# A change to a kernel

A Trainium2 kernel in raw Bass. Each change is traced through the code before it is run; then its result is given, and at the end why.

## The inputs

From the reference program:

~~~python
D_MODEL = 1024
BATCH = 1
SEQ = 512
DEPTH = 2
N_MIXERS = 2
N_HGRN_LAYERS = (DEPTH + 1) // 2
N_DSA_LAYERS = DEPTH // 2
HGRN_EXPAND = 128
HGRN_HEADS = D_MODEL // HGRN_EXPAND
HGRN_DK = HGRN_EXPAND
HGRN_DV = D_MODEL // HGRN_HEADS
HGRN_CHUNK = 32
ATT_HEADS = 16
ATT_HEAD_DIM = D_MODEL // ATT_HEADS
ATT_KV_HEADS = 2
ATT_GROUP = ATT_HEADS // ATT_KV_HEADS
IDX_HEADS = 8
IDX_HEAD_DIM = 64
TOPK_MAX = 256
Q_BLOCK = 128
DSA_SPLITS = (ATT_HEADS * ATT_HEAD_DIM, ATT_KV_HEADS * ATT_HEAD_DIM, ATT_KV_HEADS * ATT_HEAD_DIM,
              IDX_HEADS * IDX_HEAD_DIM, IDX_HEAD_DIM, IDX_HEADS)
DSA_IN_WIDTH = sum(DSA_SPLITS)
REL_BUCKETS = 32
REL_MAX_DIST = 128
D_FF = 2816
CONV_WIDTH = 3
EPS = 1e-6
NEG_BIG = -1e30
TINY = 1e-30
N_MIXERS_2 = 3
GRID_W = 64
N_HEADS = 16
HEAD_DIM = D_MODEL // N_HEADS
N_KV_HEADS = 4
ROPE_THETA = 10000.0
HY_ORDER = 2
HY_EMB_DIM = 33
HY_FILTER_WIDTH = 64
HY_FAST_DECAY = 0.3
HY_SLOW_DECAY = 1.5
HY_TARGET = 1e-2
S5_GROUP = 16
def setup_inputs(seed=0):
    out = dict(first_inputs(seed))
    for name, value in second_inputs(seed + 1).items():
        if name != "x":
            out[name + "_2"] = value
    return out
def setup_inputs(seed=0):
    import zlib
    import numpy as np
    out = dict(_drawn_inputs(seed))
    spreads = {}
    factors = {'rel_bias': 4.501,
     'ffn_conv_b': 3.834,
     'norm1_g_2': 4.652,
     'norm2_g_2': 6.547,
     'final_g_2': 2.957,
     'attn_q_gain_2': 8.0,
     'attn_k_gain_2': 8.0,
     'hy_conv_b_2': 4.749,
     'hy_f_b1_2': 4.105,
     'hy_f_b2_2': 3.017,
     'hy_f_freq_2': 8.0,
     'ffn_conv_b_2': 8.0}
    for name, (base, spread) in spreads.items():
        noise = np.random.default_rng([zlib.crc32(name.encode()), seed]).standard_normal(out[name].shape)
        drawn = base * np.exp(spread * noise) if base else spread * noise
        out[name] = __import__('jax').numpy.asarray(drawn.astype(out[name].dtype))
    for name, factor in factors.items():
        out[name] = (out[name] * factor).astype(out[name].dtype)
    return out
~~~

## The kernel

This version passes the check below. Parts that the changes do not touch are left out, as marked.

~~~python
import math
from contextlib import ExitStack
import numpy as np
import concourse.bass as bass
from concourse import mybir
F = mybir.dt.float32
R = mybir.dt.float32r
ALU = mybir.AluOpType
ACTF = mybir.ActivationFunctionType
AX_X = mybir.AxisListType.X
MUL, ADD, SUB = ALU.mult, ALU.add, ALU.subtract
L = 512
D = 1024
NT = D // 128
# ... lines 15 to 27 left out
STAT, OTHER, OB, HB = 7, 3, 3, 7
# ... lines 29 to 33 left out
UNITS = {"dsa": [(j, tt, 128 * (tt + 1)) for j in range(8) for tt in range(4)],
         "attn": [(j, tt, L) for j in range(8) for tt in range(4)]}
ALAG = 3
TBANK = (4, 7)
def logit_bank(u, e):
    return 2 * (u % 2) + e
# ... lines 40 to 46 left out
ADA = {0: (0, 0, 6), 1: (0, 6, 6), 2: (1, 0, 12)}
# ... lines 48 to 55 left out
    at = 0
# ... lines 57 to 66 left out
def shape_constants():
# ... lines 68 to 84 left out
    inv = (f32(1.0) / (f32(10000.0) ** (np.arange(n_freq, dtype=f32) / f32(n_freq)))).astype(f32)
    pos = np.arange(L)
    ang = np.concatenate([(pos // 64).astype(f32)[:, None] * inv, (pos % 64).astype(f32)[:, None] * inv], axis=1)
# ... lines 88 to 93 stand in the diff
    perm[i, i + 1] = 1.0
    c["perm"] = perm
    order = np.concatenate([np.arange(0, L, 2), np.arange(1, L, 2)])
# ... lines 97 to 115 left out
    def then_inc(self, sem, by):
        return self
# ... lines 118 to 122 left out
    def wait_ge(self, sem, value):
        if self.e is not None and self.seen.get(sem, 0) < value:
            self.seen[sem] = value
            self.e.wait_ge(sem, value)
    @property
    def matmul(self):
        return self.e.matmul if self.e else nothing
# ... lines 130 to 133 left out
    def activation(self):
        return self.e.activation if self.e else nothing
# ... lines 136 to 142 left out
    def tensor_tensor(self):
        return self.e.tensor_tensor if self.e else nothing
    @property
    def tensor_scalar(self):
        return self.e.tensor_scalar if self.e else nothing
    @property
    def scalar_tensor_tensor(self):
        return self.e.scalar_tensor_tensor if self.e else nothing
# ... lines 151 to 157 left out
    def reciprocal(self):
        return self.e.reciprocal if self.e else nothing
# ... lines 160 to 169 left out
    def memset(self):
        return self.e.memset if self.e else nothing
# ... lines 172 to 178 left out
    def mark(self, name, *events, by=1):
        self.total[name] = self.total.get(name, 0) + by
        for event in events:
            self.value[event] = (name, self.total[name])
        self.newest[name.split("_")[0]] = (name, self.total[name])
        return (self.handles[name] if self.handles else None), by
    def end(self, engine, stage):
        self.value["end", stage, engine] = self.newest[engine]
    def at(self, *event):
        if self.counted is None:
            return None, 0
        name, value = self.counted[event]
        return self.handles[name], value
# ... lines 192 to 197 left out
        placed, at = [], 0
# ... lines 199 to 262 left out
def build(nc, A, out):
    ctx = ExitStack()
    with ctx:
        names = [0]
# ... lines 267 to 273 stand in the diff
        wh = [sb([128, CW], R) for _ in range(NW)]
        wl = [sb([128, CW], R) for _ in range(NW)]
        vec = sb([128, NVEC])
        ident, ones = sb([128, 128]), sb([128, 128])
        quad = sb([128, 4, L])
# ... lines 279 to 284 stand in the diff
        cact = sb([128, 8])
# ... lines 286 to 291 left out
        with ExitStack() as st:
            H = Memory()
# ... lines 294 to 305 left out
        with ExitStack() as st:
            S = Memory()
# ... lines 308 to 324 left out
        with ExitStack() as st:
            T = Memory()
            T.q = sb([128, 8, L], stack=st)
# ... lines 328 to 334 stand in the diff
            T.PT = [sb([128, 4, L], stack=st), quad]
            T.mx, T.nm, T.sm, T.rs = (sb([128, 8], stack=st) for _ in range(4))
# ... lines 337 to 348 left out
        def v(name, i=0, n=1):
            a, m = VEC[name]
            assert i + n <= m
            return vec[:, a + i:a + i + n]
# ... lines 353 to 392 left out
        mark, at = signals.mark, signals.at
        def pe_program(pe):
            mark, at, end = signals.mark, signals.at, signals.end
            freed = [None] * 8
            def wait_bank(b):
                for event in freed[b] or ():
                    pe.wait_ge(*at(*event))
# ... lines 400 to 412 left out
            def project(sem, key, banks, done, then, tile=None, ready=None, rows=None, cols=(0, 1)):
                it = items[key]
                a, b = w_views(it)
                tile = tile or (lambda k: (hh[:, k, :], hl[:, k, :]))
                rows = rows or range(it["kt"])
                wait_weights(key)
                if rows[0] == 0:
                    for j in cols:
                        wait_bank(banks[j])
                for k in rows:
                    for event in ready(k):
                        pe.wait_ge(*at(*event))
                    for j in cols:
                        bk = banks[j]
                        c = slice(128 * j, 128 * j + 128)
                        last = k == it["kt"] - 1
                        m = product(ps[bk][:, :], [((a[:, k, c], b[:, k, c]), tile(k))], k == 0, last)
                        if last:
                            m.then_inc(*mark(sem, done[j], *([("used", key)] if j == 1 else [])))
                            freed[bk] = then[j]
# ... lines 433 to 441 left out
            def sums(bank, squares, first, last):
                for tt in range(4):
# ... lines 444 to 461 stand in the diff
                            wait_bank((STAT, OTHER)[i])
                        pe.wait_ge(*at("sq", r, i, j))
                        sums((STAT, OTHER)[i], (ht if i else sq)[j % 2], j == 0, j == NT - 1).then_inc(
                            *mark("pe_stat", ("sq_used", r, i, j), *([("stat", r, i)] if j == NT - 1 else [])))
# ... lines 466 to 472 stand in the diff
                        project(sem, keys[n], banks[n % 2], names, then, tile=tile, ready=ready, cols=(1,))
                    else:
                        project(sem, keys[n], banks[n % 2], names, then, tile=tile, ready=ready)
# ... lines 476 to 504 left out
            def hgrn():
# ... lines 506 to 550 left out
                def values(h):
                    i, hc = h % 2, slice(128 * h, 128 * h + 128)
                    wait_bank(OB)
                    for c in range(4):
                        for tt in range(4):
                            pe.wait_ge(*at("i", c, tt))
                    pe.wait_ge(*at("collect", h, 7))
                    pe.wait_ge(*at("collect", h, 8))
                    for s in range(2):
                        pe.matmul(ps[OB][:, 256:512], H.I[:, s, hc], H.SO[:, 256 * s:256 * s + 256], start=s == 0, stop=False, **kw)
                    pe.matmul(ps[OB][:, 128:256], H.I[:, 0, hc], H.SO[:, 512:640], start=False, stop=False, **kw)
                    pe.matmul(ps[OB][:, 384:512], H.I[:, 2, hc], H.SO[:, 640:768], start=False, stop=False, **kw).then_inc(
                        *mark("pe_hgrn", ("far_used", h)))
                    pe.wait_ge(*at("collect", h, 6))
                    pe.wait_ge(*at("collect", h, None))
                    for tt in range(4):
                        c = slice(128 * tt, 128 * tt + 128)
                        m = pe.matmul(ps[OB][:, c], H.I[:, tt, hc], H.S[i][:, c], start=False, stop=tt == 3, **kw)
                    m.then_inc(*mark("pe_hgrn", ("o_mm", h)))
                    freed[OB] = [("o", h)]
                def head_sums(h):
# ... lines 572 to 579 stand in the diff
                for h in range(8):
                    for i, n in enumerate(ORDER):
                        if h < 7 and i < NT:
# ... lines 583 to 587 left out
                        if i == 6 and h:
# ... lines 589 to 597 stand in the diff
                ready = lambda k: [("h", stage, k, "hi"), ("h", stage, k, "lo")]
                done, turns = [0], [0]
# ... lines 600 to 639 left out
            def attend(stage, logits, value, M):
# ... lines 641 to 653 left out
                def values(j):
                    b = OBANK[j % 2]
                    if j >= 2:
                        for part in ("hi", "lo"):
                            pe.wait_ge(*at("h", f"{stage}_o", j - 2, part))
                    else:
                        wait_bank(b)
                    for tt in range(4):
                        for e in range(2):
                            pe.wait_ge(*at("pt", stage, 4 * j + tt, e))
                    for s in range(4):
                        q0 = 128 * s if stage == "dsa" else 0
                        for e in range(2):
                            m = pe.matmul(ps[b][64 * e:64 * e + 64, q0:L], value(j, s), M.PT[e][:, s, q0:L], start=s == 0, stop=s == 3,
# ... lines 668 to 680 stand in the diff
                ready = lambda k: [("h", "dsa", k, "hi"), ("h", "dsa", k, "lo")]
                for c in range(2):
                    project("pe_dsa", ("dsa", "ix", c), (0, 1) if c else (2, 3), [("qi_mm", 2 * c + i) for i in range(2)],
# ... lines 684 to 740 left out
                residual("pe_dsa", 5, [("dsa", "out", j) for j in range(4)], ((2, 3), (4, 5)),
# ... lines 742 to 751 stand in the diff
                def rotate_middle(n):
                    b1, b2 = ((4, 5), (6, 7))[n % 2]
                    wait_bank(b1)
# ... lines 755 to 785 stand in the diff
                for g in range(2):
                    project("pe_attn", ("attn", "kk", g), (0, 1) if g else (2, 3), [("rot_mm", 2 * g + i) for i in range(2)],
# ... lines 788 to 817 left out
            def hyena():
# ... lines 819 to 928 left out
                residual("pe_hy", 14, [("hy", "out", j) for j in range(4)], ((2, 3), (4, 5)),
# ... lines 930 to 936 stand in the diff
# ... lines 937 to 962 left out
        def act_program(act):
# ... lines 964 to 967 left out
            def split(number):
# ... lines 969 to 975 left out
                elif it["before"] is not None:
                    act.wait_ge(*at("used", by_number[it["before"]]["key"]))
# ... lines 978 to 986 stand in the diff
                    t = ht[j % 2]
# ... lines 988 to 990 left out
                    else:
                        act.wait_ge(*at("t", stage, j))
                        m = act.activation(hh[:, j, :], t[:, :], ACTF.Identity, bias=mod[:, shift + j:shift + j + 1])
                    m.then_inc(*mark("act_h", ("h", stage, j, "hi")))
# ... lines 995 to 1001 stand in the diff
                    act.activation(warm[:, :], eps[:, :], ACTF.Sqrt).then_inc(*mark("act_stat"))
                for i in ((0, 1) if gain else (0,)):
                    g = v("final_norm", j) if i else 1.0
                    act.wait_ge(*at("x", r, j))
                    dst = (ht if i else sq)[j % 2]
# ... lines 1007 to 1009 left out
            def residual(r, keys, stats=True, gain=False):
                for n in range(4):
                    if stats:
                        squares(r, 2 * n, gain)
                        squares(r, 2 * n + 1, gain)
                    if n < 3 or not stats:
                        ahead(keys[n])
# ... lines 1017 to 1031 left out
            def hgrn():
# ... lines 1033 to 1047 left out
                def head_inputs(h):
# ... lines 1049 to 1057 left out
                    act.copy(H.Q[i][:, :], ps[1][:, :]).then_inc(*mark("act_hgrn", ("q", h)))
                    act.wait_ge(*at("lb", 5))
# ... lines 1060 to 1066 stand in the diff
                        act.wait_ge(*at("far_used", h - 1))
                    dst, src = (H.SO[:, 0:512], slice(0, 512)) if n == 8 else (H.SO[:, 512:768], slice(0, 256))
                    act.copy(dst, ps[level_bank(h, n)][:, src]).then_inc(*mark("act_hgrn", ("collect", h, n)))
                head_inputs(0)
                ahead(("hgrn", "fq", 0))
                for h in range(8):
                    for i in range(len(ORDER)):
                        if h < 7 and i == 7:
# ... lines 1075 to 1080 stand in the diff
                    act.wait_ge(*at("o_mm", h))
                    if h >= 2:
                        act.wait_ge(*at("o2_sum", h - 2))
# ... lines 1084 to 1086 left out
                    else:
                        act.wait_ge(*at("h", "hgrn", 6 + h, "lo"))
# ... lines 1089 to 1099 stand in the diff
                if n not in ADA:
                    return
                layer, b0, blocks = ADA[n]
# ... lines 1103 to 1177 left out
            def dsa(before):
# ... lines 1179 to 1222 left out
                def soften(u, e):
                    j, tt, keys = UNITS["dsa"][u]
                    if tt == 0 and e == 0 and j < 7:
                        load_bias(j + 1)
                    P, c = S.P[2 * (u % 4) + e][:, 0:keys], 2 * (u % 4) + e
                    act.wait_ge(*at("max", "dsa", u))
                    act.activation(P, P, ACTF.Exp, bias=S.nm[:, c:c + 1], scale=1.0, accum_out=S.sm[:, c:c + 1]).then_inc(
                        *mark("act_dsa", ("exp", "dsa", u, e)))
                attend("dsa", S, soften)
# ... lines 1232 to 1238 stand in the diff
                shifted("attn", 0, ("ffn1", "down", len(GROUPS) - 1, 3))
            def attention(before):
                fence(before)
                waiting = []
                def rotate(n, b, gain):
# ... lines 1244 to 1247 left out
                    act.activation(T.qg[i][:, :], ps[b][:, :], ACTF.Copy, scale=gain).then_inc(*mark("act_attn", ("rot_g", n)))
                    if n >= 2:
                        act.wait_ge(*at("rot_sum", n - 2))
# ... lines 1251 to 1257 stand in the diff
                for g in range(2):
# ... lines 1259 to 1264 left out
                for c in range(4):
                    turn([4 + 2 * c, 5 + 2 * c], (0, 1) if c % 2 else (2, 3), v("q_gain"))
# ... lines 1267 to 1275 stand in the diff
                end("act", "attn")
            def hyena(before):
# ... lines 1278 to 1359 left out
                for j in range(8):
# ... lines 1361 to 1365 left out
                    act.activation(hh[:, j, :], Y.u[:, j, :], ACTF.Copy).then_inc(*mark("act_h", ("h", "hy_o", j, "hi")))
# ... lines 1367 to 1380 stand in the diff
            hgrn()
            normalise("ffn0", 1, 1, ("hgrn", "out", 3))
# ... lines 1383 to 1396 left out
        def dve_program(dve):
# ... lines 1398 to 1401 left out
            def step(*name):
                return mark("dve_step", name)
# ... lines 1404 to 1413 left out
                    split_low(after)
# ... lines 1415 to 1423 stand in the diff
                    if j < NT:
# ... lines 1425 to 1431 stand in the diff
                        t, high = ht[k % 2], hh[:, k, :].bitcast(F)
# ... lines 1433 to 1438 left out
                            within()
# ... lines 1440 to 1446 stand in the diff
                dve.wait_ge(*at("mod", 2 if layer else 1))
                dve.tensor_scalar(g1c[:, :], mod[:, base + 8:base + 16], 1.0, None, ADD).then_inc(*step("g1", stage, 0))
# ... lines 1449 to 1452 left out
            def residual(r, banks, keys, scale=None, stats=True):
                for n in range(4):
                    for i in range(2):
                        j, b = 2 * n + i, banks[n % 2][i]
                        dve.wait_ge(*at("res", r, j))
                        dve.wait_ge(*at("x", r - 1, j))
                        if scale is None:
                            m = dve.tensor_tensor(x[:, j, :], x[:, j, :], ps[b][:, :], ADD)
                        else:
                            m = dve.scalar_tensor_tensor(x[:, j, :], ps[b][:, :], mod[:, scale + j:scale + j + 1], x[:, j, :], MUL, ADD)
                        m.then_inc(*mark("dve_x", ("x", r, j)))
                    if n < 3 or not stats:
                        ahead(keys[n])
# ... lines 1466 to 1472 left out
                    dve.tensor_copy(x[:, j, :], ps[j % 4][:, :]).then_inc(*mark("dve_x", ("x", 0, j)))
                split_low(0)
            def hgrn():
# ... lines 1476 to 1530 left out
                def head_output(h):
# ... lines 1532 to 1534 left out
                    dve.tensor_tensor(H.M[:, h, :], H.M[:, h, :], ht[i][:, :], MUL).then_inc(*mark("dve_hgrn", ("m_o", h)))
                    dve.wait_ge(*at("m_o", h))
# ... lines 1537 to 1543 stand in the diff
                    dve.tensor_scalar(H.P[i][:, :], H.P[i][:, :], lbt[:, 3, h:h + 1], lbt[:, 2, h:h + 1], MUL, ADD).then_inc(
# ... lines 1545 to 1547 left out
                    for k, n in enumerate(ORDER):
# ... lines 1549 to 1554 left out
                        if k == 4:
# ... lines 1556 to 1567 stand in the diff
                stage = f"ffn{n}"
                convs0, convs1, offset = conv_weights(n)
                r0, slot = FFN_R[n], 0
                scale = None if n < 2 else scale_of(stage)
# ... lines 1572 to 1630 left out
                if n in ADA:
                    layer, b0, blocks = ADA[n]
                    c0, width = 4 * b0, 4 * blocks
# ... lines 1634 to 1637 left out
            def attend(stage, M, soften):
                units = UNITS[stage]
                n, sem = len(units), f"dve_{stage}"
# ... lines 1641 to 1652 stand in the diff
                        dve.wait_ge(*at("turned", stage, u, 1))
                        if j:
                            dve.wait_ge(*at("value", stage, j - 1))
                        dve.tensor_copy(M.PT[1][:, 0:keys // 128, 128 * tt:128 * tt + 128],
# ... lines 1657 to 1662 stand in the diff
# ... lines 1663 to 1716 left out
            def end_and_modulated():
# ... lines 1718 to 1720 left out
                dve.tensor_tensor(g1c[:, :], g1c[:, :], v("norm1", 0, 8), MUL).then_inc(*step("g1", "attn", 1))
# ... lines 1722 to 1728 stand in the diff
                dve.wait_ge(*at("mean", "half"))
                dve.tensor_tensor(two, two, one, MUL).then_inc(*mark("dve_stat", ("mean", "attn")))
                dve.wait_ge(*at("rms", "attn"))
                dve.reciprocal(two, two).then_inc(*step("second"))
# ... lines 1733 to 1749 stand in the diff
                            dve.wait_ge(*at(name))
                    if n >= 2:
                        dve.wait_ge(*at("rot", n - 2))
# ... lines 1753 to 1769 stand in the diff
# ... lines 1770 to 1773 left out
                        ahead(("attn", "v"))
# ... lines 1775 to 1787 stand in the diff
            def hyena(before):
# ... lines 1789 to 1874 left out
                    dve.tensor_tensor(dst[:, 2, :], e[:, 0:256], ps[bB][:, 0:256], SUB).then_inc(*step(name, "cos", i, ft))
# ... lines 1876 to 1945 left out
                    dve.tensor_tensor(hl[:, j, :], Y.u[:, j, :], hh[:, j, :].bitcast(F), SUB).then_inc(*mark("dve_h", ("h", "hy_o", j, "lo")))
# ... lines 1947 to 1949 left out
                dve.wait_ge(*at("h", "hy_o", 6, "hi"))
                dve.tensor_tensor(hl[:, 6, :], Y.u[:, 6, :], hh[:, 6, :].bitcast(F), SUB).then_inc(*mark("dve_h", ("h", "hy_o", 6, "lo")))
# ... lines 1952 to 1962 stand in the diff
# ... lines 1963 to 1982 left out
        def pool_program(pool):
# ... lines 1984 to 1987 left out
            def low(dst, src, high, sem, name):
                pool.wait_ge(*at(*name, "hi"))
                pool.tensor_tensor(dst, src, high.bitcast(F), SUB).then_inc(*mark(sem, (*name, "lo")))
# ... lines 1991 to 1996 stand in the diff
# ... lines 1997 to 2067 left out
        def sp_program(sp):
# ... lines 2069 to 2108 left out
            load("cadd", S.cadd[:, :], A["c_cadd"])
# ... lines 2110 to 2116 stand in the diff
            fence("ffn2")
# ... lines 2118 to 2202 left out
~~~

## The check

Each version is built for the chip and then run in the instruction-level simulator with its race detector on. The run must end, and the outputs must be finite and agree with the reference within bounds. A version can fail by a data race, a semaphore race, a deadlock, NaN or inf, wrong values, a read of memory that it has not written, or a refusal by the build. The simulator fills memory that was never written with NaN and refuses most reads of bytes that still belong to an earlier tile.

## Change 1, to the kernel above

~~~diff
--- before.py
+++ after.py
@@ -88,6 +88,8 @@
     pair = (np.arange(128) % 64) // 2
     c["cos"] = np.cos(ang).astype(f32)[:, pair].T
     c["sin"] = np.sin(ang).astype(f32)[:, pair].T
+    g = np.arange(128) // 64
+    c["pairs"] = (g[:, None] == np.arange(2)[None, :]).astype(f32)
     perm = np.zeros((128, 128), f32)
     i = np.arange(0, 128, 2)
     perm[i + 1, i] = -1.0
@@ -267,7 +269,10 @@
         def sb(shape, dt=F, stack=ctx):
             names[0] += 1
             return stack.enter_context(nc.sbuf_tensor(f"sb{names[0]}", list(shape), dt))
-        ps = [ctx.enter_context(nc.psum_tensor(f"ps{b}", [128, 512], F)) for b in range(8)]
+        banks8 = ctx.enter_context(nc.psum_tensor("ps", [128, 8, 512], F))
+        ps = [banks8[:, b, :] for b in range(8)]
+        FB = (4, 5, 6, 7)
+        factor, factor_2 = banks8[:, 4:8, 0:128], banks8[:, 4:8, 128:256]
         x = sb([128, NT, L])
         hh, hl = sb([128, NT, L], R), sb([128, NT, L], R)
         raw = [sb([128, CW]) for _ in range(NRAW)]
@@ -279,6 +284,7 @@
         sq, ht = ([quad[:, 2 * i + n, :] for n in range(2)] for i in range(2))
         rb = [sb([128, L]) for _ in range(2)]
         eps, warm = sb([128, 1]), sb([128, 1])
+        block_of = sb([128, 4])
         acc4 = sb([128, 1024])
         acc = [acc4[:, 512 * i:512 * i + 512] for i in range(2)]
         mod = sb([128, 96])
@@ -328,7 +334,8 @@
             T.kr = sb([128, 4, L], stack=st)
             T.V = sb([128, 4, 256], stack=st)
             T.cos, T.sin = sb([128, L], stack=st), sb([128, L], stack=st)
-            T.perm = sb([128, 128], stack=st)
+            T.perm, T.pairs = sb([128, 128], stack=st), sb([128, 2], stack=st)
+            T.rq, T.nrq = sb([128, 64], stack=st), sb([128, 64], stack=st)
             T.qg = [sb([128, L], stack=st) for _ in range(2)]
             T.t2 = [sb([128, L], stack=st) for _ in range(2)]
             T.P = [sb([128, L], stack=st) for _ in range(4)] + T.qg + T.t2
@@ -444,18 +451,18 @@
                     m = pe.matmul(ps[bank][32 * tt:32 * tt + 32, 0:128], ones[:, 0:32], squares[:, 128 * tt:128 * tt + 128],
                                   start=first, stop=last, skip_group_check=True)
                 return m
-            def spread(bank, i, name):
+            def spread(to, i, name):
                 pe.wait_ge(*at("inverse", *name))
                 for tt in range(4):
                     p = slice(32 * tt, 32 * tt + 32)
-                    if tt:
-                        pe.wait_ge(*at("spread", *name, tt - 1))
-                    pe.matmul(ps[bank][:, 128 * tt:128 * tt + 128], ones[p, :], rb[i][p, 0:128], start=True, stop=True,
-                              skip_group_check=True).then_inc(*mark("pe_stat", ("spread", *name, tt), *([("spread", *name)] if tt == 3 else [])))
+                    wait_bank(FB[tt])
+                    m = pe.matmul(ps[FB[tt]][:, to:to + 128], ones[p, :], rb[i][p, 0:128], start=True, stop=True, skip_group_check=True)
+                m.then_inc(*mark("pe_stat", ("spread", *name)))
             def normalise(stage, i):
-                spread(STAT, i, (stage,))
-                freed[STAT] = [("t", stage, 7)]
-            def residual(sem, r, keys, banks, ready, tile=None, stats=True, gain=False):
+                spread(0, i, (stage,))
+                for b in FB:
+                    freed[b] = [("t", stage, 7)]
+            def residual(sem, r, keys, banks, ready, tile=None, stats=True, gain=False, amid=None):
                 def squared(j):
                     for i in ((0, 1) if gain else (0,)):
                         if j == 0:
@@ -466,7 +473,11 @@
                 for n in range(4):
                     names = [("res", r, 2 * n + i) for i in range(2)]
                     then = [[("x", r, 2 * n + i)] for i in range(2)]
-                    if stats and n == 3:
+                    if amid and n == 0:
+                        project(sem, keys[n], banks[n % 2], names, then, tile=tile, ready=ready, rows=range(NT - 1))
+                        amid()
+                        project(sem, keys[n], banks[n % 2], names, then, tile=tile, ready=ready, rows=(NT - 1,))
+                    elif stats and n == 3:
                         project(sem, keys[n], banks[n % 2], names, then, tile=tile, ready=ready, cols=(0,))
                         squared(4)
                         squared(5)
@@ -572,8 +583,11 @@
                     wait_bank(HB)
                     pe.wait_ge(*at("o2", h))
                     sums(HB, sq[h % 2], True, True).then_inc(*mark("pe_hgrn", ("o2_sum", h)))
+                    freed[HB] = [("rms", "head", h)]
                 def head_spread(h):
-                    spread(HB, (h + 1) % 2, ("head", h))
+                    pe.wait_ge(*at("diagonal", h))
+                    wait_bank(HB)
+                    pe.matmul(ps[HB][:, :], ones[:, :], rb[1][:, :], start=True, stop=True).then_inc(*mark("pe_stat", ("spread", "head", h)))
                     freed[HB] = [("m", h)]
                 head(0, None)
                 n_level = 0
@@ -589,9 +603,8 @@
                             head_spread(h - 1)
                     values(h)
                 head_sums(7)
-                head_spread(7)
                 residual("pe_hgrn", 1, [("hgrn", "out", j) for j in range(4)], ((2, 3), (4, 5)),
-                         lambda k: [("h", "mix", k, "hi"), ("h", "mix", k, "lo")])
+                         lambda k: [("h", "mix", k, "hi"), ("h", "mix", k, "lo")], amid=lambda: head_spread(7))
                 end("pe", "hgrn")
             def ffn(n):
                 stage, sem = f"ffn{n}", "pe_ffn"
@@ -668,13 +681,13 @@
                                           skip_group_check=True)
                     m.then_inc(*mark(sem, ("value", stage, j)))
                 for i in range(n + ALAG + 1):
+                    u = i - ALAG - 1
+                    if u >= 0 and u % 4 == 3:
+                        values(u // 4)
                     if 0 <= i - ALAG < n:
                         turn(i - ALAG)
                     if i < n:
                         logits(i).then_inc(*mark(sem, ("logits", stage, i)))
-                    u = i - ALAG - 1
-                    if u >= 0 and u % 4 == 3:
-                        values(u // 4)
                 for j in (6, 7):
                     freed[OBANK[j % 2]] = [("h", f"{stage}_o", j, "hi"), ("h", f"{stage}_o", j, "lo")]
             def dsa():
@@ -742,10 +755,11 @@
                          lambda k: [("h", "dsa_o", k, "hi"), ("h", "dsa_o", k, "lo")])
                 end("pe", "dsa")
             def end_and_modulated():
-                spread(STAT, 1, ("attn",))
-                freed[STAT] = [("t", "attn", 7)]
-                spread(OTHER, 0, ("final",))
-                freed[OTHER] = [("x", 9, 7)]
+                freed[OTHER] = [("mean", "attn")]
+                spread(0, 1, ("attn",))
+                spread(128, 0, ("final",))
+                for b in FB:
+                    freed[b] = [("t", "attn", 7), ("x", 9, 7)]
             def attention():
                 ready = lambda k: [("h", "attn", k, "hi"), ("h", "attn", k, "lo")]
                 waiting = dict(middle=[], end=[])
@@ -755,31 +769,37 @@
                     for name in ("cos", "sin", "perm"):
                         pe.wait_ge(*at(name))
                     pe.wait_ge(*at("rot_sq", n))
-                    for e in range(2):
-                        for half in range(2):
-                            p = 64 * e + 32 * half
-                            m = pe.matmul(ps[b1][p:p + 32, 0:256], ones[64 * e:64 * e + 64, 0:32], sq[n % 2][64 * e:64 * e + 64, 256 * half:256 * half + 256],
-                                          start=True, stop=True, skip_group_check=True)
+                    if n < 4:
+                        for e in range(2):
+                            for half in range(2):
+                                p = 64 * e + 32 * half
+                                m = pe.matmul(ps[b1][p:p + 32, 0:256], ones[64 * e:64 * e + 64, 0:32],
+                                              sq[n % 2][64 * e:64 * e + 64, 256 * half:256 * half + 256], start=True, stop=True, skip_group_check=True)
+                    else:
+                        pe.wait_ge(*at("pairs"))
+                        for tt in range(4):
+                            m = pe.matmul(ps[b1][:, 2 * tt:2 * tt + 2], sq[n % 2][:, 128 * tt:128 * tt + 128], T.pairs[:, :], start=True, stop=True,
+                                          skip_group_check=True)
                     m.then_inc(*mark("pe_attn", ("rot_sum", n)))
+                    freed[b1] = [("rms", "rot", n)]
                     pe.wait_ge(*at("rot_g", n))
                     wait_bank(b2)
                     pe.matmul(ps[b2][:, :], T.perm[:, :], T.qg[n % 2][:, :], start=True, stop=True).then_inc(*mark("pe_attn", ("rot_perm", n)))
                     freed[b2] = [("rot_sin", n)]
                 def rotate_end(n):
-                    b1 = ((4, 5), (6, 7))[n % 2][0]
                     pe.wait_ge(*at("inverse", "rot", n))
-                    for half in range(2):
-                        if half:
-                            pe.wait_ge(*at("spread", "rot", n, 0))
+                    for half, b in enumerate(((4, 5), (6, 7))[n % 2]):
+                        wait_bank(b)
                         for e in range(2):
                             p = slice(64 * e + 32 * half, 64 * e + 32 * half + 32)
-                            m = pe.matmul(ps[b1][64 * e:64 * e + 64, 256 * half:256 * half + 256], ones[p, 0:64], rb[n % 2][p, 0:256],
+                            m = pe.matmul(ps[b][64 * e:64 * e + 64, 0:256], ones[p, 0:64], rb[n % 2][p, 0:256],
                                           start=True, stop=True, skip_group_check=True)
-                        m.then_inc(*mark("pe_stat", ("spread", "rot", n, half), *([("spread", "rot", n)] if half else [])))
-                    freed[b1] = [("rot", n)]
+                        freed[b] = [("rot", n)]
+                    m.then_inc(*mark("pe_stat", ("spread", "rot", n)))
                 def turn(new):
                     for n in waiting["end"]:
-                        rotate_end(n)
+                        if n < 4:
+                            rotate_end(n)
                     for n in waiting["middle"]:
                         rotate_middle(n)
                     waiting["end"], waiting["middle"] = waiting["middle"], new
@@ -930,7 +950,7 @@
                          lambda k: [("h", "hy_o", k, "hi"), ("h", "hy_o", k, "lo")])
                 end("pe", "hy")
             def finish():
-                spread(STAT, 1, ("final2",))
+                spread(0, 1, ("final2",))
                 for tt in range(4):
                     for half in range(2):
                         b = (2 * tt + half) % 4
@@ -978,9 +998,9 @@
                 act.activation(wh[w][:, 0:n], raw[it["r"]][:, 0:n], ACTF.Copy).then_inc(*mark("act_hi", ("hi", it["key"])))
             def ahead(key):
                 split(items[key]["i"] + NW)
-            def rms(i, bank, n, done, name, width=128):
+            def rms(dst, bank, n, done, name):
                 act.wait_ge(*at(*done))
-                act.activation(rb[i][:, 0:width], ps[bank][:, 0:width], ACTF.Sqrt, bias=eps[:, 0:1], scale=1024.0 / n).then_inc(
+                act.activation(dst, ps[bank][:, 0:dst.shape[1]], ACTF.Sqrt, bias=eps[:, 0:1], scale=1024.0 / n).then_inc(
                     *mark("act_stat", ("rms", *name)))
             def shifted(stage, shift, then=None):
                 for j in range(NT):
@@ -995,7 +1015,7 @@
                 if then:
                     ahead(then)
             def normalise(stage, i, r, then, shift=None):
-                rms(i, STAT, D, ("stat", r, 0), (stage,))
+                rms(rb[i][:, 0:128], STAT, D, ("stat", r, 0), (stage,))
                 shifted(stage, shift, then)
             def squares(r, j, gain):
                 if j == 4:
@@ -1060,7 +1080,19 @@
                     act.wait_ge(*at("k_raw", h))
                     act.activation(H.K[i][:, :], H.K[i][:, :], ACTF.Copy, scale=lbt[:, 3, h:h + 1]).then_inc(*mark("act_hgrn", ("k", h)))
                 def head_rms(h):
-                    rms((h + 1) % 2, HB, 128, ("o2_sum", h), ("head", h))
+                    rms(rb[0][:, 128 * (h % 2):128 * (h % 2) + 128], HB, 128, ("o2_sum", h), ("head", h))
+                def head_diagonal(h):
+                    act.wait_ge(*at("inverse", "head", h))
+                    act.wait_ge(*at("block_of"))
+                    if h:
+                        act.wait_ge(*at("spread", "head", h - 1))
+                    for tt in range(4):
+                        act.activation(rb[1][:, 128 * tt:128 * tt + 128], rb[0][:, 128 * (h % 2):128 * (h % 2) + 128], ACTF.Copy,
+                                       scale=block_of[:, tt:tt + 1]).then_inc(*mark("act_stat", ("diagonal", h)))
+                def mix_high(j):
+                    act.wait_ge(*at("m", j))
+                    act.wait_ge(*at("used", ("hgrn", "fq", 7)))
+                    act.activation(hh[:, j, :], H.M[:, j, :], ACTF.Copy).then_inc(*mark("act_h", ("h", "mix", j, "hi")))
                 def collect(h, n):
                     act.wait_ge(*at("scores", h, n))
                     if h:
@@ -1075,6 +1107,10 @@
                             head_inputs(h + 1)
                         if i == 3 and h:
                             head_rms(h - 1)
+                        if i == 5 and h:
+                            head_diagonal(h - 1)
+                        if h == 7 and i < 6:
+                            mix_high(i)
                     collect(h, 7)
                     collect(h, 8)
                     i = h % 2
@@ -1089,11 +1125,10 @@
                     act.activation(ht[i][:, :], ps[OB][:, :], ACTF.Copy, scale=v("gate_norm")).then_inc(*mark("act_hgrn", ("o", h)))
                     if h < 7:
                         ahead(("hgrn", "fq", h + 1))
+                mix_high(6)
                 head_rms(7)
-                act.wait_ge(*at("spread", "head", 7))
-                for j in range(NT):
-                    act.wait_ge(*at("m", j))
-                    act.activation(hh[:, j, :], H.M[:, j, :], ACTF.Copy).then_inc(*mark("act_h", ("h", "mix", j, "hi")))
+                head_diagonal(7)
+                mix_high(7)
                 residual(1, [("hgrn", "out", j) for j in range(4)])
                 end("act", "hgrn")
             def ada_load(n, slot):
@@ -1232,7 +1267,7 @@
                 residual(5, [("dsa", "out", j) for j in range(4)])
                 end("act", "dsa")
             def end_and_modulated():
-                rms(0, STAT, D, ("stat", 8, 0), ("final",))
+                rms(rb[0][:, 0:128], STAT, D, ("stat", 8, 0), ("final",))
                 act.wait_ge(*at("mean", "attn"))
                 act.activation(rb[1][:, 0:128], rb[1][:, 0:128], ACTF.Sqrt, bias=eps[:, 0:1], scale=1024.0 * 1024.0 / D).then_inc(
                     *mark("act_stat", ("rms", "attn")))
@@ -1251,7 +1286,7 @@
                     act.activation(sq[i][:, :], ps[b][:, :], ACTF.Square).then_inc(*mark("act_attn", ("rot_sq", n)))
                 def turn(new, banks, gain):
                     for n in waiting:
-                        rms(n % 2, ((4, 5), (6, 7))[n % 2][0], 64, ("rot_sum", n), ("rot", n), 256)
+                        rms(rb[n % 2][:, 0:256] if n < 4 else T.rq[:, 8 * n - 32:8 * n - 24], ((4, 5), (6, 7))[n % 2][0], 64, ("rot_sum", n), ("rot", n))
                     waiting[:] = new
                     for i, n in enumerate(new):
                         rotate(n, banks[i], gain)
@@ -1267,9 +1302,10 @@
                     ahead(("attn", "q", c))
                 turn([], None, None)
                 def soften(u, e):
-                    c = 2 * (u % 4) + e
+                    j, tt, keys = UNITS["attn"][u]
+                    c, q = 2 * (u % 4) + e, 8 * j + 2 * tt + e
                     act.wait_ge(*at("max", "attn", u))
-                    act.activation(T.P[c][:, :], ps[logit_bank(u, e)][:, :], ACTF.Exp, bias=T.nm[:, c:c + 1], scale=0.125,
+                    act.activation(T.P[c][:, :], ps[logit_bank(u, e)][:, :], ACTF.Exp, bias=T.nm[:, c:c + 1], scale=T.rq[:, q:q + 1],
                                    accum_out=T.sm[:, c:c + 1]).then_inc(*mark("act_attn", ("exp", "attn", u, e), ("logits_read", "attn", u, e)))
                 attend("attn", T, soften)
                 residual(10, [("attn", "out", j) for j in range(4)])
@@ -1367,14 +1403,14 @@
                 residual(14, [("hy", "out", j) for j in range(4)])
                 end("act", "hy")
             def finish():
-                rms(1, STAT, D, ("stat", 17, 0), ("final2",))
+                rms(rb[1][:, 0:128], STAT, D, ("stat", 17, 0), ("final2",))
                 fence("ffn3")
                 for tt in range(4):
                     act.wait_ge(*at("out_turned", tt, 0))
                     act.copy(ot[:, tt, 0:512], ps[(2 * tt) % 4][:, :]).then_inc(*mark("act_end", ("out", tt, 0)))
             begin()
             end("act", "begin")
-            rms(0, STAT, D, ("stat", 0, 0), ("hgrn",))
+            rms(rb[0][:, 0:128], STAT, D, ("stat", 0, 0), ("hgrn",))
             split(1)
             shifted("hgrn", None)
             split(2)
@@ -1415,9 +1451,11 @@
             def low(dst, src, high, sem, name):
                 dve.wait_ge(*at(*name, "hi"))
                 dve.tensor_tensor(dst, src, high.bitcast(F), SUB).then_inc(*mark(sem, (*name, "lo")))
-            def inverse(i, name, width=128):
+            def inverse(t, name):
                 dve.wait_ge(*at("rms", *name))
-                dve.reciprocal(rb[i][:, 0:width], rb[i][:, 0:width]).then_inc(*mark("dve_stat", ("inverse", *name)))
+                dve.reciprocal(t, t).then_inc(*mark("dve_stat", ("inverse", *name)))
+            def blocks(t):
+                return t.rearrange("p (t q) -> p t q", t=4)
             def shifted(stage, r, gain, shift, then=None, within=None):
                 dve.wait_ge(*at("spread", stage))
                 for j in range(NT + 1):
@@ -1425,7 +1463,7 @@
                         dve.wait_ge(*at("x", r, j))
                         if j >= 2:
                             dve.wait_ge(*at("h", stage, j - 2, "lo"))
-                        dve.scalar_tensor_tensor(ht[j % 2][:, :], x[:, j, :], gain(j), ps[STAT][:, :], MUL, MUL).then_inc(*mark("dve_h", ("t", stage, j)))
+                        dve.scalar_tensor_tensor(blocks(ht[j % 2]), blocks(x[:, j, :]), gain(j), factor, MUL, MUL).then_inc(*mark("dve_h", ("t", stage, j)))
                     if j:
                         k = j - 1
                         dve.wait_ge(*at("h", stage, k, "hi"))
@@ -1440,7 +1478,7 @@
                 if then:
                     ahead(then)
             def normalise(stage, i, r, gain, shift=None, then=None, within=None):
-                inverse(i, (stage,))
+                inverse(rb[i][:, 0:128], (stage,))
                 shifted(stage, r, gain, shift, then, within)
             def modulated(stage, i, r, layer, gain, first, then):
                 base = 48 * layer + 8 * first
@@ -1537,7 +1575,7 @@
                     dve.wait_ge(*at("spread", "head", h))
                     dve.tensor_tensor(H.M[:, h, :], H.M[:, h, :], ps[HB][:, :], MUL).then_inc(*mark("dve_hgrn", ("m", h)))
                 def head_inverse(h):
-                    inverse((h + 1) % 2, ("head", h))
+                    inverse(rb[0][:, 128 * (h % 2):128 * (h % 2) + 128], ("head", h))
                 for h in range(8):
                     i = h % 2
                     dve.wait_ge(*at("f", h))
@@ -1556,12 +1594,14 @@
                             ahead(("hgrn", "fq", h))
                         if k == 6 and h:
                             head_output(h - 1)
+                        if h == 7 and k > 3:
+                            low(hl[:, k - 4, :], H.M[:, k - 4, :], hh[:, k - 4, :], "dve_h", ("h", "mix", k - 4))
                     for n in ORDER[-LAG:]:
                         collect(h, n)
+                low(hl[:, 6, :], H.M[:, 6, :], hh[:, 6, :], "dve_h", ("h", "mix", 6))
                 head_inverse(7)
                 head_output(7)
-                for j in range(NT):
-                    low(hl[:, j, :], H.M[:, j, :], hh[:, j, :], "dve_h", ("h", "mix", j))
+                low(hl[:, 7, :], H.M[:, 7, :], hh[:, 7, :], "dve_h", ("h", "mix", 7))
                 residual(1, ((2, 3), (4, 5)), [("hgrn", "out", j) for j in range(4)])
                 end("dve", "hgrn")
             def ffn(n, before):
@@ -1641,12 +1681,6 @@
                 def finish(j):
                     low(hl[:, j, :], ps[OBANK[j % 2]][:, :], hh[:, j, :], "dve_h", ("h", f"{stage}_o", j))
                 for i in range(n + ALAG + 1):
-                    u = i - 1
-                    if 0 <= u < n:
-                        c = slice(2 * (u % 4), 2 * (u % 4) + 2)
-                        for e in range(2):
-                            dve.wait_ge(*at("exp", stage, u, e))
-                        dve.reciprocal(M.rs[:, c], M.sm[:, c]).then_inc(*mark(sem, ("rs", stage, u)))
                     u = i - ALAG
                     if 0 <= u < n:
                         j, tt, keys = units[u]
@@ -1657,6 +1691,12 @@
                                         ps[TBANK[1]][:, 0:keys].rearrange("p (s q) -> p s q", q=128)).then_inc(*mark(sem, ("pt", stage, u, 1)))
                     if i < n:
                         soften(i)
+                    u = i - 1
+                    if 0 <= u < n:
+                        c = slice(2 * (u % 4), 2 * (u % 4) + 2)
+                        for e in range(2):
+                            dve.wait_ge(*at("exp", stage, u, e))
+                        dve.reciprocal(M.rs[:, c], M.sm[:, c]).then_inc(*mark(sem, ("rs", stage, u)))
                     u = i - ALAG - 1
                     if u >= 0 and u % 4 == 3:
                         finish(u // 4)
@@ -1722,7 +1762,7 @@
                 dve.wait_ge(*at("g1", "attn", 1))
                 dve.tensor_tensor(g1c[:, :], g1c[:, :], v("final_norm", 0, 8), MUL).then_inc(*step("g1", "attn", 2))
                 one, two = (rb[i][:, 0:128] for i in range(2))
-                inverse(0, ("final",))
+                inverse(one, ("final",))
                 dve.wait_ge(*at("inverse", "final"))
                 dve.wait_ge(*at("stat", 8, 1))
                 dve.tensor_tensor(two, one, ps[OTHER][:, 0:128], MUL).then_inc(*step("mean", "half"))
@@ -1733,17 +1773,25 @@
                 dve.wait_ge(*at("second"))
                 dve.scalar_tensor_tensor(two, two, 32.0, one, MUL, MUL).then_inc(*mark("dve_stat", ("inverse", "attn")))
                 dve.wait_ge(*at("g1", "attn", 2))
+                dve.wait_ge(*at("spread", "final"))
                 shifted("attn", 8, lambda j: g1c[:, j:j + 1], 0, ("ffn1", "down", len(GROUPS) - 1, 3))
-                dve.wait_ge(*at("spread", "final"))
                 for j in range(NT):
-                    dve.scalar_tensor_tensor(x[:, j, :], x[:, j, :], v("final_norm", j), ps[OTHER][:, :], MUL, MUL).then_inc(*mark("dve_x", ("x", 9, j)))
+                    dve.scalar_tensor_tensor(blocks(x[:, j, :]), blocks(x[:, j, :]), v("final_norm", j), factor_2, MUL, MUL).then_inc(*mark("dve_x", ("x", 9, j)))
             def attention(before):
                 fence(before)
                 waiting = dict(middle=[], end=[])
                 def rotate_middle(n):
                     i = n % 2
                     b2 = ((4, 5), (6, 7))[i][1]
-                    inverse(i, ("rot", n), 256)
+                    if n < 4:
+                        inverse(rb[i][:, 0:256], ("rot", n))
+                    else:
+                        r, nr = (t[:, 8 * n - 32:8 * n - 24] for t in (T.rq, T.nrq))
+                        inverse(r, ("rot", n))
+                        dve.wait_ge(*at("inverse", "rot", n))
+                        dve.tensor_scalar(nr, r, -4.0, None, MUL).then_inc(*mark("dve_attn", ("factor_q", n)))
+                        dve.wait_ge(*at("factor_q", n))
+                        dve.tensor_scalar(r, r, 4.0, None, MUL).then_inc(*mark("dve_attn", ("factor_q", n)))
                     dve.wait_ge(*at("rot_perm", n))
                     if n == 0:
                         for name in ("cos", "sin", "perm"):
@@ -1753,17 +1801,21 @@
                     dve.tensor_tensor(T.t2[i][:, :], ps[b2][:, :], T.sin[:, :], MUL).then_inc(*mark("dve_attn", ("rot_sin", n)))
                     dve.tensor_tensor(T.qg[i][:, :], T.qg[i][:, :], T.cos[:, :], MUL).then_inc(*mark("dve_attn", ("rot_cos", n)))
                     dve.wait_ge(*at("rot_cos", n))
-                    dve.tensor_tensor(T.t2[i][:, :], T.t2[i][:, :], T.qg[i][:, :], ADD).then_inc(*mark("dve_attn", ("rot_t", n)))
+                    if n < 4:
+                        dve.tensor_tensor(T.t2[i][:, :], T.t2[i][:, :], T.qg[i][:, :], ADD).then_inc(*mark("dve_attn", ("rot_t", n)))
+                    else:
+                        dve.tensor_tensor(T.q[:, n - 4, :], T.t2[i][:, :], T.qg[i][:, :], ADD).then_inc(*mark("dve_attn", ("rot_t", n), ("rot", n)))
                 def rotate_end(n):
                     i = n % 2
-                    b1 = ((4, 5), (6, 7))[i][0]
-                    dst = T.kr[:, n, :] if n < 4 else T.q[:, n - 4, :]
                     dve.wait_ge(*at("rot_t", n))
                     dve.wait_ge(*at("spread", "rot", n))
-                    dve.tensor_tensor(dst, T.t2[i][:, :], ps[b1][:, :], MUL).then_inc(*mark("dve_attn", ("rot", n)))
+                    wide = banks8[:, 4 + 2 * i:6 + 2 * i, 0:256]
+                    two = lambda t: t.rearrange("p (a q) -> p a q", a=2)
+                    dve.tensor_tensor(two(T.kr[:, n, :]), two(T.t2[i][:, :]), wide, MUL).then_inc(*mark("dve_attn", ("rot", n)))
                 def turn(new):
                     for n in waiting["end"]:
-                        rotate_end(n)
+                        if n < 4:
+                            rotate_end(n)
                     for n in waiting["middle"]:
                         rotate_middle(n)
                     waiting["end"], waiting["middle"] = waiting["middle"], new
@@ -1775,13 +1827,16 @@
                 turn([])
                 turn([])
                 def soften(u):
+                    j, tt, keys = UNITS["attn"][u]
                     c = 2 * (u % 4)
                     dve.wait_ge(*at("logits", "attn", u))
                     for e in range(2):
                         dve.tensor_reduce(T.mx[:, c + e:c + e + 1], ps[logit_bank(u, e)][:, :], AX_X, ALU.max).then_inc(
                             *mark("dve_attn", ("mx", "attn", u, e)))
                     dve.wait_ge(*at("mx", "attn", u, 1))
-                    dve.tensor_scalar(T.nm[:, c:c + 2], T.mx[:, c:c + 2], -0.125, None, MUL).then_inc(*mark("dve_attn", ("max", "attn", u)))
+                    dve.wait_ge(*at("factor_q", 4 + j))
+                    dve.tensor_tensor(T.nm[:, c:c + 2], T.mx[:, c:c + 2], T.nrq[:, 8 * j + 2 * tt:8 * j + 2 * tt + 2], MUL).then_inc(
+                        *mark("dve_attn", ("max", "attn", u)))
                 attend("attn", T, soften)
                 residual(10, ((2, 3), (4, 5)), [("attn", "out", j) for j in range(4)], scale_of("attn"))
                 end("dve", "attn")
@@ -1952,11 +2007,11 @@
                 residual(14, ((2, 3), (4, 5)), [("hy", "out", j) for j in range(4)], scale_of("hy"))
                 end("dve", "hy")
             def finish():
-                inverse(1, ("final2",))
+                inverse(rb[1][:, 0:128], ("final2",))
                 dve.wait_ge(*at("spread", "final2"))
                 for j in range(NT):
                     dve.wait_ge(*at("x", 17, j))
-                    dve.scalar_tensor_tensor(x[:, j, :], x[:, j, :], v("final2", j), ps[STAT][:, :], MUL, MUL).then_inc(*mark("dve_x", ("x", 18, j)))
+                    dve.scalar_tensor_tensor(blocks(x[:, j, :]), blocks(x[:, j, :]), v("final2", j), factor, MUL, MUL).then_inc(*mark("dve_x", ("x", 18, j)))
                 fence("ffn3")
                 for tt in range(4):
                     dve.wait_ge(*at("out_turned", tt, 1))
@@ -1991,6 +2046,12 @@
             def begin():
                 pool.memset(ones[:, :], 1.0).then_inc(*mark("pool_begin", ("ones",)))
                 pool.memset(eps[:, :], 1024 * EPS).then_inc(*mark("pool_begin", ("eps",)))
+                pool.wait_ge(*at("eps"))
+                pool.memset(block_of[:, :], 0.0).then_inc(*mark("pool_begin", ("no_block",)))
+                pool.wait_ge(*at("no_block"))
+                for tt in range(4):
+                    pool.memset(block_of[32 * tt:32 * tt + 32, tt:tt + 1], 1.0).then_inc(*mark("pool_begin", ("block_of",)))
+                pool.wait_ge(*at("block_of"))
             def hgrn():
                 fence("begin")
                 pool.wait_ge(*at("scratch"))
@@ -2110,7 +2171,7 @@
             w1 = items["attn", "kk", 0]["i"]
             weights(w0 + 6, w1 + 6)
             fence("ffn1")
-            for name, t in (("cos", T.cos), ("sin", T.sin), ("perm", T.perm)):
+            for name, t in (("cos", T.cos), ("sin", T.sin), ("perm", T.perm), ("pairs", T.pairs)):
                 load(name, t[:, :], A[f"c_{name}"])
             w2 = items["hy", "in", 0]["i"]
             weights(w1 + 6, w2 + 6)
~~~

### Trace

1. Hunks in order.
   - `c["pairs"]` is a [128,2] head mask.
   - PSUM becomes one tensor `banks8`, with `ps[b]` as its slices; `factor` and `factor_2` are views over banks 4 to 7.
   - New SBUF: `block_of` [128,4], `T.pairs` [128,2], `T.rq` and `T.nrq` [128,64].
   - PE `spread` writes one block per bank of `FB`; `normalise` frees all four; `residual` gains `amid`.
   - PE `head_sums` and `head_spread` go through `rb[1]` and event `diagonal`; `head_spread(7)` moves inside the residual.
   - PE `attend` puts `values` ahead of `turn`.
   - PE `end_and_modulated` spreads at columns 0 and 128.
   - PE rotation splits at n<4: keys use two banks, queries use `T.pairs`.
   - ACT: `rms(dst,...)`, `head_diagonal`, `mix_high`, and `soften` with `scale=T.rq`.
   - DVE: `inverse(t,name)`, blocked operands, early `low`, `rs` moved after `soften`, `factor_q` twice per query n, new `T.nm`.
   - Pool: memsets of `block_of`. SP: load of `pairs`.

2. `banks8` is 8*512*4 = 16 KiB per partition, exactly PSUM. Bank b is `[:, b, :]`, 2 KiB. In `shifted`, position 128*tt+q pairs with bank 4+tt, column q, which is where `spread` writes `ps[FB[tt]][:, to:to+128]`. Is a DVE read across four banks legal? The Trainium skill's advanced details page says trn2 can read several PSUM banks in one instruction. `in1` is the only PSUM tensor input. This is sound.

3. Row tiles in `spread`: p = 0, 32, 64, 96 go to banks 4, 5, 6, 7. The old waits between tiles existed because all four shared a bank. The skill's PSUM page forbids different row tiles in one bank at once, and here the banks differ. Bank 7 also held the sums. `pe.wait_ge(*at("inverse", *name))` follows the ACT read of them. Within `end_and_modulated`, the second spread puts tile tt in the same bank as the first spread's tile tt, so the row tile is the same. `wait_bank(FB[tt])` covers earlier readers where `freed` is set; some of those lines are left out.

4. `end_and_modulated` on DVE: does `shifted` read bank 4 while PE still writes columns 128:256? The wait on `("spread","final")` now stands before `shifted`, so both spreads are complete. `freed[b]` lists `t attn 7` and `x 9 7`, which holds later PE writers back.

5. HGRN heads. `rb[0]` slot h%2 holds 1/(32 rms), repeated over each group of 32 partitions. `head_diagonal` writes four blocks of `rb[1]`, zero outside partition group tt, and ones^T times `rb[1]` sums 32 copies to 1/rms. All four activations mark `("diagonal", h)`. The table keeps the last value, and PE waits only after all four, so it waits for the complete write. `if h: act.wait_ge(*at("spread","head",h-1))` protects `rb[1]`. Pool's `block_of` is marked four times and every wait on it comes after the fourth, so that is also satisfiable.

6. `mix_high`: at h=7, ACT i=0..5 writes `hh[:, 0..5]`. `m` 5 came from `head_output(5)` in h=6, and the `used` event of `("hgrn","fq",7)` ends PE's reads of `hh` and `hl`. DVE's `low` at k=4 needs only `mix_high(0)`. The length of `ORDER` is left out; ten entries would give j=0..5, with 6 and 7 done by hand. PE runs rows 0..6 of `("hgrn","out",0)`, then `head_spread(7)`, then row 7. Row 6 needs m 6, from DVE h=7, k=6, so no cycle shows. The split projection of the residual uses banks 2 and 3, while the spread uses 7.

7. `attend` reorder. At i=7, PE issues `values(0)`, needing pt 0..3, which ACT and DVE copied at i=3..6; then `turn(4)`, then `logits(7)`. DVE at i=7 waits for `value 0` before the copy of unit 4, and PE has already issued it. On the last trip, i=35, u=31 gives `values(7)`. DVE `rs(i-1)` now follows `soften(i)`. At i=7, `nm` columns of slot 3 are rewritten, last read by exp 3, which DVE waited on at i=4. That is ordered.

8. Query factors. For n=4 the four matmuls give ps[4][:, 0:8], K=128, M=128, N=2, column 2*tt+e. `rms` reads 8 columns into `T.rq[:, 0:8]`; n=11 takes 56:64. ACT yields sqrt(16*sum+...) = 32 rms, the reciprocal is 1/(32 rms), and times 4 it is 0.125/rms. This agrees with the old 0.125 on normalised queries. The index 8*j+2*tt+e with j=n-4 matches. Each `start=True` clears bits only, and nothing accumulates later. The values are right if the instructions run.

9. Can the two `factor_q` steps run? DVE code for n=4:
   - `dve.tensor_scalar(nr, r, -4.0, ...)` with `mark("dve_attn", ("factor_q", n))`
   - `dve.wait_ge(*at("factor_q", n))`
   - `dve.tensor_scalar(r, r, 4.0, ...)` with `mark("dve_attn", ("factor_q", n))`

   `mark` does `self.value[event] = (name, self.total[name])`, so a second mark of the same event replaces the first. `at` does not return the running value but `self.counted[event]`. It also serves events not yet marked, such as ACT's waits on DVE events while DVE's program comes later in the source. `counted` must therefore be a finished count from an earlier pass.

10. Numbers: let `dve_attn` stand at T before the negative factor. The counting pass records T+1, then overwrites it with T+2. In the emitting pass the first instruction raises the semaphore to T+1, and the wait between the two asks for T+2. Is it suppressed by `seen`? `seen.get(sem, 0) < value` holds, as no earlier DVE wait on `dve_attn` reached T+2, so it is emitted. Can another increment supply it? In the printed lines `dve_attn` is incremented only by DVE instructions, and the next one is the positive factor behind this very wait. DVE blocks on itself, on every schedule.

11. What follows the stall: `rot_sin` 4, `rot` 4 and `factor_q` 4 never come. PE and ACT stop at later rotations. Unlike step 5's repeated marks, this event is waited on between its own marks. For keys (n<4) the branch is not entered, so keys 0..3 pass first.

12. Remaining places. Key `rotate_end` writes columns 0:256 of banks b1 and b2 after `rot_sin` and `rms`; within each bank, e=0 and e=1 take different row and column tiles, on partitions 0:64 and 64:128. The old form also issued those two side by side in one bank. `finish` uses `factor` after its spread, and its output turns use banks 0..3.

13. Weighing: the earlier stages show no certain fault in the printed lines. Step 10's self-wait is certain given the two-pass table, and is met at the first query rotation, before any attention output. The forecast is a hang on the Vector queue, found as a deadlock.

Verdict before the run: it deadlocks (chance of passing: 5 in 100).

### Result

The version deadlocked.

~~~text
DeadlockException: Deadlock detected!
simulate(): machine quiescent with 61 timeline(s) still parked — deadlock:
  core 0 I-16910: parked on SemWait { wait: SyncWait { sync_type: semaphore, id: 132, ant_name: Some("act_attn"), wait_mode: sem_ge_imm, wait_value: Some(18), wait_reg: None }, receive_overhead_ns: 29 }
  core 0 I-2386: parked on SemWait { wait: SyncWait { sync_type: semaphore, id: 147, ant_name: Some("dve_attn"), wait_mode: sem_ge_imm, wait_value: Some(21), wait_reg: None }, receive_overhead_ns: 8 }
[cut]
~~~

## Trying a fix

Step 10. Key marks give T=16: both factor marks raise dve_attn to 17 and 18, while DVE waits for 18 between them. The printed wait for 21 is rot 4, downstream; the act_attn 18 wait likely follows. DVE's wait is likely cut. The negative factor needs its own event.

~~~diff
--- before.py
+++ after.py
@@ -1790,6 +1790,6 @@
                         inverse(r, ("rot", n))
                         dve.wait_ge(*at("inverse", "rot", n))
-                        dve.tensor_scalar(nr, r, -4.0, None, MUL).then_inc(*mark("dve_attn", ("factor_q", n)))
-                        dve.wait_ge(*at("factor_q", n))
+                        dve.tensor_scalar(nr, r, -4.0, None, MUL).then_inc(*mark("dve_attn", ("minus_factor_q", n)))
+                        dve.wait_ge(*at("minus_factor_q", n))
                         dve.tensor_scalar(r, r, 4.0, None, MUL).then_inc(*mark("dve_attn", ("factor_q", n)))
                     dve.wait_ge(*at("rot_perm", n))
~~~

The wait now asks for the count that the negative factor itself supplies, so DVE goes on; factor_q keeps the later count, which covers both factors for soften. No count or space changes. The attention softmax with its per-query scale, the reordered attend there and the final blocked spread were not reached before the stall, so a second fault may be hidden there. The printed waits and the factor arithmetic look consistent, which makes a pass likely. Chance of passing: 86 in 100.

The patched version passed the check.

The pass (not run on a chip) confirms that a separate event removes the stall. That is a cure: both products and their order stay, and nothing is given up. The printed lines show no other wait between two marks of one name. The count of 16 and the reading of 21 as `rot` 4 assume no left-out `dve_attn` marks; the cause stated both as fact, and the pass settles neither. No hunk was tested alone.

## Why change 1 failed

The deciding rule comes from the code: `mark` assigns, so the last mark of an event wins, and `at` reads the finished table. Before the change, queries took the key path and `soften` used the constants 0.125 and -0.125, so no factor event existed. A chip would be harmed too (not run): the Trainium skill's page on debugging hangs lists unsatisfiable semaphore waits as a cause of hangs.

The trace in hindsight. The forecast was right, and step 10 decided it. One detail of step 1 is false and bears on nothing later: `head_sums` does not go through `rb[1]` or `diagonal`; it still sums `sq[h % 2]` and only gains a `freed[HB]` entry. The result settles that the run stalls; its list does not confirm step 11's account of where PE and ACT stop. Step 6 rested on the unseen length of `ORDER`, and step 3 on partly unseen `freed` lines. Step 10's claim that only DVE raises `dve_attn` covers printed lines only. The patched version keeps the other changes, so what steps 2 to 8 and 12 judged sound did not fail its check; that says nothing of a chip.

To carry over. When a change marks one event name on two instructions in a table that keeps the last count, look for a wait on that name that the last marking instruction must itself follow, on the same queue as here or through another queue. Such a wait stalls unless other increments of the semaphore supply the count. Waits that the last mark does not depend on, as for `("diagonal", h)`, are not blocked by the repeated name.
